# Two-layer model with convolution, differential attention and a feed-forward part

A Trainium2 kernel in Tile, and a series of changes to it. Each change is traced through the code, then its result is given.

Each of the two layers runs a mixing phase (a 31-tap gated convolution beside four heads of differential attention) and then a feed-forward phase, over 1024 tokens of width 1024. The mixing phase is written as Python generators that `Flow` resumes by estimated engine clocks; this fixes only the order in which instructions are emitted, and each `Ring` holds back the emission of a tile until the tile `bufs` places earlier has been freed. TensorE does products on operands split into a high and a low part (`prod`), VectorE and ScalarE evacuate PSUM, GpSimd does small sums and powers, and the SP queue moves data. Attention keeps unnormalised exponentials `e` with their row sums in `sm`, combines two maps in `comb`, multiplies by the values and normalises each head's row in `norm`. Semaphores and slot waits are derived from the tile accesses in emission order.

## The inputs

The reference program's inputs, by name, type and shape:

~~~text
x: float32 [1, 1024, 1024]
pre_mix_norm: float32 [2, 1024]
w_in: float32 [2, 1024, 2560]
conv_w: float32 [2, 31, 512]
conv_b: float32 [2, 512]
conv_ln_g: float32 [2, 512]
conv_ln_b: float32 [2, 512]
lambda_q1: float32 [2, 64]
lambda_k1: float32 [2, 64]
lambda_q2: float32 [2, 64]
lambda_k2: float32 [2, 64]
subln_g: float32 [2, 128]
w_out: float32 [2, 1024, 1024]
post_mix_norm: float32 [2, 1024]
pre_ffn_norm: float32 [2, 1024]
w_up: float32 [2, 1024, 5632]
ffn_conv_w: float32 [2, 3, 5632]
ffn_conv_b: float32 [2, 5632]
w_down: float32 [2, 2816, 1024]
post_ffn_norm: float32 [2, 1024]
~~~

## The kernel

This version passes the check below. Parts that the changes do not touch are left out, as marked.

~~~python
import heapq
import math
from collections import deque
from contextlib import ExitStack
import numpy as np
import concourse.bass as bass
from concourse import mybir
F32 = mybir.dt.float32
F32R = mybir.dt.float32r
AF = mybir.ActivationFunctionType
ALU = mybir.AluOpType
AX = mybir.AxisListType
PSUM = bass.MemoryType.PSUM
DRAM = bass.MemoryType.DRAM
P = 128
D = 1024
T = 1024
DEPTH = 2
HB = 512
NH = 4
HD = 64
CK = 31
DFF = 2816
NFT = DFF // P
EPS = 1e-6
NEG = -1.0e30
LAG = 2
G = 4
HOOK_A = 1
HOOK_B = 3
TAP_OFF = (0, 0, 0, 0)
YW = 1040
W_LAT = 3.5
MV_LAT = 3.5
ROPE = "dve"
WHOLE = (1, 2)
FILL = "c00 q00 c01 q01 c10 q10 c11 q11 c20 q20 c21 q21 c30 q30 c31 q31 w"
LASTORD = ((0,), (1,))
TAIL = 4
TAIL_END = 4
E_BUFS = 4
SEQ = "q0 a00 Q0 a01 c1 t0 f0 q1 a10 Q1 a11 c2 t1 f1 q2 a20 Q2 a21 c3 t2 f2 q3 a30 Q3 t3"
CB = ((9, 0, 1, 2), (0, 1, 2, 3))
_ORDER = [
    "x", "wmix", "wupd", "norms", "cw", "cvec", "lamv", "subg", "fw", "fb",
    "cos", "sin", "ident", "nmask",
]
class Flow:
    LAT = 0.2
    AHEAD = 0.25
    def __init__(self):
        self.clk = dict(pe=0.0, dve=0.0, act=0.0, pool=0.0)
        self.due, self.blocked, self.seen, self.n = [], {}, set(), 0
        self.fill, self.taps = deque(), deque()
    @property
    def now(self):
        return self.clk["pe"]
    def op(self, eng, cost, ready=0.0):
        t = max(self.clk[eng], self.now, ready) + cost
        self.clk[eng] = t
        return t + self.LAT
    def spawn(self, gen, t=0.0):
        self.n += 1
        heapq.heappush(self.due, (max(t, self.now), self.n, gen))
    def set(self, *key):
        self.seen.add(key)
        for gen in self.blocked.pop(key, ()):
            self.spawn(gen)
    def step(self, gen):
        w = next(gen, None)
        if w is None:
            return
        if isinstance(w, tuple):
            if w in self.seen:
                self.spawn(gen)
            else:
                self.blocked.setdefault(w, []).append(gen)
        else:
            self.spawn(gen, w)
    def advance(self, queue):
# ... lines 81 to 92 left out
        return False
    def add(self, queue, gen):
        queue.append([gen, None])
    def run(self):
# ... lines 97 to 113 left out
    def __init__(self, flow, bufs):
        self.flow, self.bufs, self.n, self.rel = flow, bufs, 0, {}
    def get(self):
        while True:
            i = self.n - self.bufs
            if i >= 0:
                t = self.rel.get(i)
                if t is None:
                    yield ("ring", id(self), i)
                    continue
                if t > self.flow.now:
                    yield t
                    continue
            self.n += 1
            return self.n - 1
    def free(self, i, t=0.0):
        self.rel[i] = t
        self.flow.set("ring", id(self), i)
def build(tc, ap, out):
    nc = tc.nc
    ve, se, po, pe, sy = nc.vector, nc.scalar, nc.gpsimd, nc.tensor, nc.sync
    f32 = lambda t: t.bitcast(F32)
    def mv(dst, src):
        sy.dma_start(f32(dst), f32(src))
    with ExitStack() as top:
        def pool(st, name, **kw):
            return st.enter_context(tc.tile_pool(name=name, **kw))
# ... lines 141 to 150 left out
        def const(name, shape, dt=F32):
            return cst.tile(shape, dt, tag=name, name=name)
        def load_x(src, tag="xr"):
            t = xs.tile([P, YW if tag == "y" else D], F32, tag=tag, name="xr", bufs=2 if tag == "y" else 1)[:, 0:D]
            sy.dma_start(t, src)
            return t
        def gvec(l, i):
            t = par.tile([P, 30 + T], F32, tag="gb", name=f"gb{l}_{i}")[:, 0:D]
            sy.dma_start(t, ap["norms"][l, i:i + 1].broadcast_to([P, D]))
            return t
# ... lines 161 to 163 left out
        ident = const("ident", [P, P])
        sy.dma_start(ident, ap["ident"])
        identr = const("identr", [P, P], mybir.dt.bfloat16)
        ve.tensor_copy(identr, ident)
        g_pre = gvec(0, 0)
        x0 += [first_x(1), first_x(2)]
        nmask = xs.tile([P, P], F32, tag="m0", name="nmask", bufs=4)
        sy.dma_start(nmask, ap["nmask"])
        nmaskr = const("nmaskr", [P, P], mybir.dt.bfloat16)
        ve.tensor_copy(nmaskr, nmask)
        cos = const("cosT", [P, 8, 8])
        sy.dma_start(cos, ap["cos"])
        sin = const("sinT", [P, 8, 8])
        sy.dma_start(sin, ap["sin"])
        negh = const("negh", [P, 8])
        ve.memset(negh, -0.5)
        def params(l):
            p = {}
            li = 0.8 - 0.6 * math.exp(-0.3 * l)
            def ptile(key, shape):
                return par.tile(shape, F32, tag=key, name=f"{key}{l}", bufs=1)
            cw = ptile("cw", [P, 4, CK])
            sy.dma_start(cw, ap["cw"][l])
            ve.tensor_scalar(cw, cw, 0.5, None, op0=ALU.mult)
            cws = ptile("cws", [P, 4, (CK + 1) // 2])
            ve.tensor_copy(cws[:, :, 0], cw[:, :, 0])
            cw2 = cw[:, :, 1:CK].rearrange("p c (m two) -> p c two m", two=2)
            ve.tensor_tensor(cws[:, :, 1:], cw2[:, :, 0], cw2[:, :, 1], op=ALU.add)
            cv = ptile("cv", [P, 3, 4])
            sy.dma_start(cv, ap["cvec"][l])
            hv = ptile("hv", [P, 2, 4])
            ve.tensor_scalar(hv, cv[:, 1:3, :], 0.5, None, op0=ALU.mult)
            sg = ptile("sg", [P, 1])
            sy.dma_start(sg, ap["subg"][l])
            ve.tensor_scalar(sg, sg, (1.0 - li) * math.sqrt(P), None, op0=ALU.mult)
            lv = xs.tile([P, 4, HD], F32, tag="m0", name="lv", bufs=4)
            sy.dma_start(lv, ap["lamv"][l:l + 1].broadcast_to([P, 4, HD]))
            ls = ptile("ls", [P, 2])
            ve.tensor_tensor(lv[:, 0:2, :], lv[:, 0:2, :], lv[:, 2:4, :], op=ALU.mult)
            ve.tensor_reduce(ls, lv[:, 0:2, :], axis=AX.X, op=ALU.add)
            se.activation(ls, ls, AF.Exp)
            nl = ptile("nl", [P, 1])
            ve.tensor_tensor(nl, ls[:, 1:2], ls[:, 0:1], op=ALU.subtract)
            ve.tensor_scalar(nl, nl, -li, None, op0=ALU.add)
            p.update(cw=cw, cws=cws, cv=cv, hv=hv, sg=sg, nl=nl)
            return p
        x1 = [[dr.tile([P, D], F32, tag=f"x1_{l}_{t}", name=f"x1_{l}_{t}") for t in range(8)] for l in range(DEPTH)]
        x2 = [[dr.tile([P, D], F32, tag=f"x2_{l}_{t}", name=f"x2_{l}_{t}") for t in range(8)] for l in range(DEPTH)]
        osp = [[[dr.tile([P, 2, HB], F32R, tag=f"os_{l}_{h}_{b}", name=f"os_{l}_{h}_{b}") for b in range(2)]
                for h in range(NH)] for l in range(DEPTH)]
        csp = [[dr.tile([P, 4, 4, P], F32, tag=f"cs_{l}_{b}", name=f"cs_{l}_{b}") for b in range(2)]
               for l in range(DEPTH)]
        def after(i, j):
            tc.add_manual_dep(i.ins, j.ins.name,
                              mybir.DependencyInfo(mybir.DependencyClass.NoSync, mybir.DependencyReason.DATA),
                              reason="order of slot use")
        def wload(wp, src, n, tag, bufs, eng=po, gate=None):
            raw = wpool.tile([P, 1024], F32, tag="raw", name="raw", bufs=2)
            sy.dma_start(raw[:, :n], src[:, :n])
            size = 768 if tag == "q" else 1024
            hi = wp.tile([P, size], F32R, tag=f"wh{tag}", name=f"wh{tag}", bufs=bufs)
            i = se.activation(hi[:, :n], raw[:, :n], AF.Copy)
            if gate is not None:
                after(i, gate)
            lo = wp.tile([P, size], F32R, tag=f"wl{tag}", name=f"wl{tag}", bufs=bufs)
            eng.tensor_tensor(lo[:, :n], raw[:, :n], f32(hi[:, :n]), op=ALU.subtract)
            return hi, lo
        def mm3(dst, terms):
            n = len(terms)
            for i, (a, b) in enumerate(terms):
                j = pe.matmul(dst, a, b, start=i == 0, stop=i == n - 1)
            return j
        def prod(ah, al, bh, bl):
            return [(ah, bh), (al, bh), (ah, bl)]
        def alloc_h(tag):
            return [hpool.tile([P, 2, 4, HB], F32R, tag=tag, name=f"{tag}_{g}") for g in range(2)]
        pows = []
        def rstd_from_sum(ss, scale):
            ve.tensor_scalar(ss, ss, scale, EPS, op0=ALU.mult, op1=ALU.add)
            r = xs.tile([P, 1], F32, tag="rs", name="rs", bufs=3)
            pows.append(po.tensor_tensor(r, ss, negh[:, 0:1], op=ALU.pow))
            return r
        def prenorm(trp, y, g, h, tt):
            xn = xs.tile([P, D], F32, tag="xn", name="xn", bufs=1)
            ss = xs.tile([P, 1], F32, tag="ss", name="ss", bufs=3)
            junk = xs.tile([P, D], mybir.dt.bfloat16, tag="m0", name="sqj", bufs=4)
# ... lines 250 to 253 left out
            for gi in range(2):
                pt = trp.tile([P, 4, P], F32, tag="tr", name="pt")
# ... lines 256 to 261 left out
        def hs(h, k, part, sl=slice(0, HB)):
            return h[k // 4][:, part, k % 4, sl]
        def first_half(ps, g, name):
            m0 = xs.tile([P, HB], F32, tag="m0", name=name, bufs=4)
            s2 = xs.tile([P, 2], F32, tag="s2", name="s2", bufs=6)
            ve.tensor_tensor(m0, ps, g, op=ALU.mult)
            se.activation(ps, ps, AF.Square, accum_out=s2[:, 0:1])
            return m0, s2
        def postnorm(ms, ps1, g, xsrc, dst, dh=1, spare=None):
            c0, c1 = (slice(0, HB), slice(HB, D)) if dh else (slice(HB, D), slice(0, HB))
            m0, s2 = ms
            if spare is None:
                y = xs.tile([P, YW], F32, tag="y", name="y", bufs=2)[:, 0:D]
# ... lines 275 to 280 left out
            ss = xs.tile([P, 1], F32, tag="ss", name="ss", bufs=3)
# ... lines 282 to 294 left out
        def behind(t, anchor):
            for i in late.pop(t, ()):
                after(i, anchor)
        for l in range(DEPTH):
            xres = xin if l == 0 else x2[l - 1]
            with ExitStack() as st:
                mx = pool(st, f"mx{l}", bufs=1, reuse_waits="tile")
                mw = pool(st, f"mw{l}", bufs=1, reuse_waits="tile")
                hh = (hA, hB)
                if l == 0:
# ... lines 305 to 308 left out
                bst = mx.tile([P, 8, 4, 6], F32, tag="bst", name="bst")
                fl = Flow()
                R = {k: Ring(fl, n) for k, n in dict(raw=2, q=4, w=2, mm=2, S=3, tr=2, o=1, m0=4, xr=1, xn=1,
                                                     e=E_BUFS, aT=2, osb=1).items()}
                dv = lambda n, k=0.07: k + n / 960
                ac = lambda n: 0.16 + n / 1400
                W, us, vs, qk, cats, ocount = {}, {}, {}, {}, {}, {}
                g_post = None
                def load(key, src, n, tag, gate=None):
                    ri = yield from R["raw"].get()
                    wi = yield from R[tag].get()
                    raw = wpool.tile([P, 1024], F32, tag="raw", name="raw", bufs=2)
                    sy.dma_start(raw[:, :n], src[:, :n])
                    fl.spawn(split(key, raw, n, tag, ri, wi, gate), fl.now + W_LAT)
                def split(key, raw, n, tag, ri, wi, gate):
                    size, bufs = (768, 4) if tag == "q" else (1024, 2)
                    hi = mw.tile([P, size], F32R, tag=f"wh{tag}", name=f"wh{tag}", bufs=bufs)
                    lo = mw.tile([P, size], F32R, tag=f"wl{tag}", name=f"wl{tag}", bufs=bufs)
                    i = se.activation(hi[:, :n], raw[:, :n], AF.Copy)
                    if gate is not None:
                        after(i, gate)
                    t = fl.op("act", ac(n))
                    po.tensor_tensor(lo[:, :n], raw[:, :n], f32(hi[:, :n]), op=ALU.subtract)
                    t = fl.op("pool", 0.1 + n / 470, t)
# ... lines 333 to 336 left out
                def loader():
# ... lines 338 to 347 left out
                    for i in range(4):
# ... lines 349 to 351 left out
                        else:
                            for j in range(2):
                                yield from load(("o", i, j), wt[:, j * HB:(j + 1) * HB], HB, "q")
                def mms(dst, terms, cost, need=None, free=None):
                    n = len(terms)
                    for k, three in enumerate(terms):
                        if need is not None and ("W", need(k)) not in fl.seen:
                            yield ("W", need(k))
                        for j, (a, b) in enumerate(three()):
                            mm = pe.matmul(dst, a, b, start=k + j == 0, stop=k == n - 1 and j == 2)
                        fl.op("pe", 3 * cost)
                        if free is not None:
                            free(k)
                        yield 0
                    return mm
                def conv_in(ct, b):
                    if b == 0:
                        if ct >= 2:
                            yield ("taps", ct - 2)
                        us[ct] = par.tile([P, 30 + T], F32, tag="gb", name="u")
                    for i in range(2):
                        im = yield from R["mm"].get()
                        ps = pmm.tile([P, HB], F32, tag="mm", name="pg" if i == 0 else "pa")
                        key = ("c", ct, i)
                        def three(k):
                            s = slice(k * P, (k + 1) * P)
                            w = W[key]
                            return prod(w[0][:, s], w[1][:, s], hs(hh[b], k, 0), hs(hh[b], k, 1))
# ... lines 380 to 386 left out
                def conv_gate(ct, b, ps, im):
                    tag = "e" if ct == 0 else "m0"
                    it = yield from R[tag].get()
                    if ct == 0:
                        tg = mx.tile([P, T], F32, tag="e", name="tg", bufs=E_BUFS)[:, 0:HB]
                    else:
                        tg = xs.tile([P, HB], F32, tag="m0", name="tg", bufs=4)
                    se.activation(tg, ps, AF.Tanh, scale=0.5)
                    t = fl.op("act", ac(HB))
                    R["mm"].free(im, t)
                    tgs[ct, b] = tg, tag, it
                    fl.set("tg", ct, b)
                def conv_out(ct, b, ps, im):
# ... lines 400 to 403 left out
                    if b == 0:
                        ve.memset(u[:, 0:30], 0.0)
                    ve.scalar_tensor_tensor(u[:, 30 + b * HB:30 + (b + 1) * HB], tg, 1.0, ps, op0=ALU.add, op1=ALU.mult)
                    t = fl.op("dve", dv(HB))
                    R["mm"].free(im, t)
                    R[tag].free(it, t)
                    fl.set("u", ct, b)
                    yield t
                def conv_taps(ct):
                    w = lambda k: p["cw"][:, ct, max(k, 0):max(k, 0) + 1]
                    wsum = lambda m: p["cws"][:, ct, m:m + 1]
                    bias = p["cv"][:, 0, ct:ct + 1]
                    NH2 = (CK + 1) // 2
                    yield ("u", ct, 0)
                    whole = ct in WHOLE
                    if whole:
                        yield ("u", ct, 1)
                    u = us[ct]
                    ev, od = (u.rearrange("p (n two) -> p two n", two=2)[:, i] for i in range(2))
                    scr = xs.tile([P, YW], F32, tag="y", name="scr", bufs=2)
                    xsum, bb = scr[:, 0:527], scr[:, 527:1040]
                    acc2 = None
                    for bs in ((0, 1),) if whole else ((0,), (1,)):
                        if bs == (1,):
                            yield ("u", ct, 1)
                        n0, n1 = bs[0] * 256, (bs[-1] + 1) * 256
                        c = dv(n1 - n0, 0.123)
                        l0 = n0 + 15 if n0 else 0
                        ve.tensor_tensor(xsum[:, l0:n1 + 15], ev[:, l0:n1 + 15], od[:, l0:n1 + 15], op=ALU.add)
                        fl.op("dve", c)
                        yield 0
                        if acc2 is None:
                            if ct > 0:
                                yield ("fin", ct - 1, 1)
                            acc2 = xs.tile([P, YW], F32, tag="y", name="acc", bufs=2)[:, 0:T].rearrange("p (a b) -> p a b", a=2)
                            accf = acc2.rearrange("p a b -> p (a b)").rearrange("p (n two) -> p two n", two=2)
                        b0 = n0 + 1 if n0 else 0
                        B, A, C = bb[:, b0:n1 + 1], accf[:, 0, n0:n1], accf[:, 1, n0:n1]
                        for m in range(NH2):
                            for dst, src, wk in ((A, ev[:, n0 + m:n1 + m], w(2 * m)),
                                                 (B, od[:, b0 - 1 + m:n1 + m], w(2 * m - 1)),
                                                 (C, xsum[:, n0 + m:n1 + m], wsum(m))):
                                if dst is B and m == 0:
                                    continue
                                if m == (1 if dst is B else 0):
                                    ve.tensor_scalar(dst, src, wk, None, op0=ALU.mult)
                                else:
                                    ve.scalar_tensor_tensor(dst, src, wk, dst, op0=ALU.mult, op1=ALU.add)
                                fl.op("dve", c)
                                yield 0
                        ve.scalar_tensor_tensor(C, A, bias, C, op0=ALU.subtract, op1=ALU.subtract)
                        fl.op("dve", c)
                        yield 0
                        ve.scalar_tensor_tensor(A, A, bias, bb[:, n0:n1], op0=ALU.add, op1=ALU.add)
                        fl.op("dve", c)
                        yield 0
                        ve.scalar_tensor_tensor(C, C, -1.0, bb[:, n0 + 1:n1 + 1], op0=ALU.mult, op1=ALU.subtract)
                        t = fl.op("dve", c)
                        yield 0
                        if bs[-1] == 1:
                            fl.set("taps", ct)
                        for b in bs:
                            fl.spawn(conv_fin(ct, b, acc2), t)
                def conv_fin(ct, b, acc2):
                    tag = "m0" if ct < 3 or b == 0 else "e"
                    im = yield from R[tag].get()
                    if tag == "m0":
                        tm = xs.tile([P, 4, P], F32, tag="m0", name="tm", bufs=4)
                    else:
                        tm = mx.tile([P, 8, P], F32, tag="e", name="tm", bufs=E_BUFS)[:, 0:4]
                    ip = yield from R["tr"].get()
                    pt = ptr.tile([P, 4, P], F32, tag="tr", name="ptc")
                    for j in range(4):
                        pe.transpose(pt[:, j], acc2[:, b, j * P:(j + 1) * P], ident)
                    t = fl.op("pe", 0.48)
                    if b == 1:
                        fl.set("fin", ct, 1)
                    yield t
                    se.activation(tm, pt, AF.Copy)
                    ta = fl.op("act", ac(HB))
                    sy.dma_start(csp[l][b][:, :, ct, :], tm)
                    R[tag].free(im, ta + MV_LAT)
                    yield ta
                    for j in range(4):
                        ve.bn_stats(bst[:, b * 4 + j, ct], pt[:, j])
                    t = fl.op("dve", 0.8)
                    R["tr"].free(ip, max(t, ta))
                    yield max(t, ta + MV_LAT)
                    fl.set("stats", ct, b)
                def qkv(h, b):
                    for tt in range(4):
                        im = yield from R["mm"].get()
                        pq = pmm.tile([P, 384], F32, tag="mm", name="pq")
                        ts = slice(tt * P, (tt + 1) * P)
                        def three(k):
                            s = slice((k % 2) * 384, (k % 2) * 384 + 384)
                            wh, wl, _ = W["q", h, k // 2]
                            return prod(hs(hh[b], k, 0, ts), hs(hh[b], k, 1, ts), wh[:, s], wl[:, s])
                        def free(k):
                            if b == 1 and tt == 3 and k % 2 == 1:
                                R["q"].free(W["q", h, k // 2][2], fl.now)
                        mm = yield from mms(pq, [lambda k=k: three(k) for k in range(8)], 0.16,
                                            lambda k: ("q", h, k // 2), free)
                        if h == 0 and b == 0:
                            anchors(2 + tt, mm)
                        fl.spawn(qkv_out(h, b, tt, pq, im), fl.now + 0.2)
                toks = {}
                def qkv_out(h, b, tt, pq, im):
                    if tt == 0:
                        ix = yield from R["xr"].get()
                        tok = xs.tile([P, 4, 4, HD], F32, tag="xr", name="tok", bufs=1)
# ... lines 515 to 517 left out
                        vs[h, b] = mx.tile([P, 4, 2, P], F32R, tag=f"v{b}", name=f"v{b}", bufs=2 - b)
# ... lines 519 to 532 left out
                def rope(h, b, tok, ix):
                    rp = ve if ROPE == "dve" else po
                    i1 = yield from R["m0"].get()
                    m1 = xs.tile([P, 4, 4, 16], F32, tag="m0", name="rp1", bufs=4)
                    i2 = yield from R["m0"].get()
                    m2 = xs.tile([P, 4, 4, 16], F32, tag="m0", name="rp2", bufs=4)
# ... lines 539 to 550 left out
                    if b == 0:
                        if h > 0:
                            yield ("S", h - 1, 7)
                        qk[h] = [mx.tile([P, T], F32R, tag=tag, name=tag) for tag in ("qs1", "qs2", "kk1", "kk2", "kl")]
                    elif ("qk", h, 0) not in fl.seen:
                        yield ("qk", h, 0)
                    for j in range(2):
                        ih = yield from R["m0"].get()
                        hi = xs.tile([P, HB], F32R, tag="m0", name="sth", bufs=4)
                        if j == 0:
                            il = yield from R["m0"].get()
                            lo = xs.tile([P, HB], F32R, tag="m0", name="stl", bufs=4)
                        ip = yield from R["tr"].get()
                        pt = ptr.tile([P, 4, P], F32, tag="tr", name="ptq")
                        for tt in range(4):
                            pe.transpose(pt[:, tt], tok[:, tt, 2 * j:2 * j + 2, :], ident)
                        t = fl.op("pe", 0.43)
                        fl.spawn(qk_out(h, b, j, pt.rearrange("p a b -> p (a b)"), ip, hi, ih,
                                        *((lo, il) if j == 0 else (None, None))), t)
                    R["xr"].free(ix, t)
                def qk_out(h, b, j, ptf, ip, hi, ih, lo, il):
                    q1, q2, k1, k2, kl = qk[h]
                    hsl = slice(b * HB, (b + 1) * HB)
                    se.activation(hi, ptf, AF.Copy, scale=0.125 if j == 0 else 1.0)
                    t = fl.op("act", ac(HB))
                    yield t
                    if j == 0:
                        ve.scalar_tensor_tensor(lo, ptf, 0.125, f32(hi), op0=ALU.mult, op1=ALU.subtract)
                        t = fl.op("dve", dv(HB), t)
                    else:
                        ve.tensor_tensor(kl[:, hsl], ptf, f32(hi), op=ALU.subtract)
                        t = fl.op("dve", dv(HB), t)
                    if j == 0:
                        mv(q1[0:64, hsl], hi[0:64])
                        mv(q2[64:128, hsl], hi[64:128])
                        mv(q1[64:128, hsl], lo[0:64])
                        mv(q2[0:64, hsl], lo[64:128])
                        R["m0"].free(il, t + MV_LAT)
                    else:
                        mv(k1[0:64, hsl], hi[0:64])
                        mv(k1[64:128, hsl], hi[0:64])
                        mv(k2[64:128, hsl], hi[64:128])
                        mv(k2[0:64, hsl], hi[64:128])
                    R["m0"].free(ih, t + MV_LAT)
                    R["tr"].free(ip, t)
                    yield t + MV_LAT
                    fl.set("qkh", h, b, j)
                    if ("qkh", h, b, 1 - j) in fl.seen:
                        fl.set("qk", h, b)
                def attn(h, b):
# ... lines 601 to 607 left out
                    for qb in range(4 * b, 4 * b + 4):
# ... lines 609 to 611 left out
                        for qs, kk, r0 in ((q1, k1, 0), (q2, k2, 64)):
                            ie = yield from R["e"].get()
                            e = mx.tile([P, T], F32, tag="e", name="e", bufs=E_BUFS)
                            pcs = []
                            for c0 in range(0, nk, HB):
                                w = min(HB, nk - c0)
                                iS = yield from R["S"].get()
                                S = pS.tile([P, HB], F32, tag="S", name="S")[:, 0:w]
                                diag = c0 + w == nk
                                cs = slice(c0, c0 + w)
                                pe.matmul(S, qs[:, qsl], kk[:, cs], start=True, stop=False)
                                pe.matmul(S, qs[r0:r0 + 64, qsl], kl[r0:r0 + 64, cs], start=False, stop=not diag)
                                if diag:
                                    pe.matmul(S[:, w - P:w], identr, nmaskr, start=False, stop=True)
                                t = fl.op("pe", 2 * max(0.107, w / 2400) + (0.06 if diag else 0))
                                pcs.append((S, c0, w, iS))
                            fl.spawn(soft(h, qb, pcs, e, ie, both, grp), t)
                        fl.set("S", h, qb)
                def soft(h, qb, pcs, e, ie, both, grp):
                    mv_ = mx.tile([P, 2], F32, tag="mxv", name="mxv", bufs=6)
                    for j, (S, c0, w, iS) in enumerate(pcs):
                        ve.tensor_reduce(mv_[:, j:j + 1], S, axis=AX.X, op=ALU.max, negate=True)
                        t = fl.op("dve", dv(w))
                    if len(pcs) == 2:
                        yield t - fl.LAT
                        ve.tensor_tensor(mv_[:, 0:1], mv_[:, 0:1], mv_[:, 1:2], op=ALU.min)
                        t = fl.op("dve", 0.07)
                    yield t
                    sm = mx.tile([P, 3], F32, tag="sm", name="sm", bufs=8)
                    for j, (S, c0, w, iS) in enumerate(pcs):
                        se.activation(e[:, c0:c0 + w], S, AF.Exp, bias=mv_[:, 0:1], accum_out=sm[:, j:j + 1])
                        t = fl.op("act", ac(w) + 0.09)
                        R["S"].free(iS, t)
                    both.append((e, ie, sm, len(pcs)))
                    if len(pcs) == 2:
                        po.tensor_tensor(sm[:, 0:1], sm[:, 0:1], sm[:, 1:2], op=ALU.add)
                        t = fl.op("pool", 0.15, t)
                    if len(both) == 1:
                        po.tensor_tensor(sm[:, 2:3], sm[:, 0:1], p["nl"], op=ALU.mult)
                        fl.op("pool", 0.15, t)
                    if len(both) == 2:
                        yield t
                        yield from comb(h, qb, both, grp)
                def comb(h, qb, both, grp):
                    nk = (qb + 1) * P
                    (a, ia, sa, n), (e2, i2, s2, _) = both
                    c = mx.tile([P, 1], F32, tag="c", name="c", bufs=6)
                    ve.reciprocal(c, s2[:, 0:1])
                    yield fl.op("dve", 0.08) - fl.LAT
                    ve.tensor_tensor(c, c, sa[:, 2:3], op=ALU.mult)
                    yield fl.op("dve", 0.07) - fl.LAT
                    ve.scalar_tensor_tensor(a[:, 0:nk], e2[:, 0:nk], c, a[:, 0:nk], op0=ALU.mult, op1=ALU.add)
                    t = fl.op("dve", dv(nk, 0.13))
                    R["e"].free(i2, t)
                    yield t
                    if qb > 0:
                        if ("T", h, qb - 1) not in fl.seen:
                            yield ("T", h, qb - 1)
                    chunks = []
                    nkt = qb + 1
                    for c0 in range(0, nkt, 4):
                        n4 = min(4, nkt - c0)
                        ip = yield from R["tr"].get()
                        pt = ptr.tile([P, 4, P], F32, tag="tr", name="pta")
                        for j in range(n4):
                            pe.transpose(pt[:, j], a[:, (c0 + j) * P:(c0 + j + 1) * P], ident)
                        t = fl.op("pe", 0.107 * n4)
                        fl.spawn(evac(h, qb, c0, n4, pt, ip), t)
                    R["e"].free(ia, t)
                    fl.set("T", h, qb)
                    fl.spawn(values(h, qb, sa, grp), t)
                aTs = {}
                def evac(h, qb, c0, n4, pt, ip):
                    ia = yield from R["aT"].get()
                    aT = mx.tile([P, 2, 4, P], F32R, tag="aT", name="aT", bufs=2)
                    se.activation(aT[:, 0, 0:n4], pt[:, 0:n4], AF.Copy)
                    t = fl.op("act", ac(n4 * P))
                    yield t
                    ve.tensor_tensor(aT[:, 1, 0:n4], pt[:, 0:n4], f32(aT[:, 0, 0:n4]), op=ALU.subtract)
                    t = fl.op("dve", dv(n4 * P), t)
                    R["tr"].free(ip, t)
                    yield t
                    aTs[h, qb, c0] = aT, ia
                    fl.set("aT", h, qb, c0)
                def values(h, qb, sa, grp):
                    v = [vs[h, 0], vs[h, 1]] if qb >= 4 else [vs[h, 0]]
                    if qb > 0 and ("O", h, qb - 1) not in fl.seen:
                        yield ("O", h, qb - 1)
                    nkt = qb + 1
                    for c0 in range(0, nkt, 4):
                        if ("aT", h, qb, c0) not in fl.seen:
                            yield ("aT", h, qb, c0)
                        if c0 == 0:
                            io = yield from R["o"].get()
                            o = pO.tile([P, 2, P], F32, tag="o", name="o")
# ... lines 707 to 717 left out
                    yield t
                    qi = qb % G
                    if qi == 0:
                        grp[1] = yield from R["osb"].get()
                        grp[0] = (mx.tile([P, G, P], F32, tag="osb", name="osb"),
                                  mx.tile([P, G], F32, tag="oss", name="oss", bufs=2),
                                  mx.tile([P, G], F32, tag="ep", name="ep", bufs=2))
                    osb, oss, ep = grp[0]
                    se.activation(osb[:, qi], o[:, 1], AF.Copy)
                    t = fl.op("act", 0.16)
                    yield t
                    ve.tensor_tensor(osb[:, qi], o[:, 0], osb[:, qi], op=ALU.add)
                    t = fl.op("dve", 0.2, t)
                    yield t
                    se.activation(o[:, 1], osb[:, qi], AF.Square, accum_out=oss[:, qi:qi + 1])
                    t = fl.op("act", 0.3)
                    R["o"].free(io, t)
                    po.tensor_tensor(ep[:, qi:qi + 1], sa[:, 0:1], sa[:, 0:1], op=ALU.mult)
                    fl.op("pool", 0.2)
                    if qi == G - 1:
                        yield t
                        yield from norm(h, qb // G, grp)
                def norm(h, b, grp):
                    osb, oss, ep = grp[0]
                    po.tensor_scalar(ep, ep, EPS * P, None, op0=ALU.mult)
                    po.tensor_tensor(ep, ep, oss, op=ALU.add)
                    po.tensor_tensor(ep, ep, negh[:, 0:G], op=ALU.pow)
                    yield fl.op("pool", 1.6)
                    for qi in range(G):
                        se.activation(osb[:, qi], osb[:, qi], AF.Copy, scale=ep[:, qi:qi + 1])
                        t = fl.op("act", 0.29)
                    yield t
                    io = yield from R["xn"].get()
                    onT = xs.tile([P, 2, HB], F32R, tag="xn", name="onT", bufs=1)
                    ip = yield from R["tr"].get()
                    pt = ptr.tile([P, G, P], F32, tag="tr", name="pto")
# ... lines 754 to 769 left out
                def conv_ln(b):
# ... lines 771 to 774 left out
                    if b == 0:
                        rel.append(("xr", (yield from R["xr"].get())))
                        c01 = xs.tile([P, 2, HB], F32, tag="xr", name="lnc", bufs=1)
# ... lines 778 to 780 left out
                        c23 = xs.tile([P, 2, HB], F32, tag="xn", name="lnc2", bufs=1)
                        cs += [c23[:, 0], c23[:, 1]]
                        sy.dma_start(c23, csp[l][b][:, 2:4].rearrange("p a b c -> p a (b c)"))
                    else:
                        cs = []
                        for i in range(2):
                            rel.append(("e", (yield from R["e"].get())))
                            c2 = mx.tile([P, 2, HB], F32, tag="e", name="lnc", bufs=E_BUFS)
# ... lines 789 to 792 left out
                    mr = mx.tile([P, 4, 2], F32, tag="mr", name="mr", bufs=2)
                    vr = mx.tile([P, 4], F32, tag="vr", name="vr", bufs=2)
# ... lines 795 to 807 left out
                    for ct in range(4):
                        if b == 0:
                            iz = [("m0", (yield from R["m0"].get()))]
                            z = xs.tile([P, HB], F32, tag="m0", name="z", bufs=4)
                            iz.append(("m0", (yield from R["m0"].get())))
                            th = xs.tile([P, HB], F32, tag="m0", name="th", bufs=4)
                        else:
                            iz = [("aT", (yield from R["aT"].get()))]
                            zt = mx.tile([P, 2, HB], F32, tag="aT", name="lnz", bufs=2)
                            z, th = zt[:, 0], zt[:, 1]
                        ip = yield from R["tr"].get()
                        pt = ptr.tile([P, 4, P], F32, tag="tr", name="ptn")
# ... lines 820 to 823 left out
                    for tag, i in rel:
                        R[tag].free(i, t)
                def swish(ct, b, ptf, ip, z, th, iz):
                    gs, bs = p["hv"][:, 0, ct:ct + 1], p["hv"][:, 1, ct:ct + 1]
                    cat = cats[b]
# ... lines 829 to 843 left out
                def load_o(b):
                    for ct in range(4):
                        yield ("ln", ct, b)
                    for h in range(NH):
                        if ("norm", h, b) not in fl.seen:
                            yield ("norm", h, b)
                        mv(cats[b][1][:, :, h], osp[l][h][b])
                        t = fl.now
                    yield t + MV_LAT
                    fl.set("cat", b)
                m0s = {}
                def wout_a():
# ... lines 856 to 859 left out
                    for tt in range(4):
                        im = yield from R["mm"].get()
                        ps = pmm.tile([P, HB], F32, tag="mm", name="pw")
                        ts = slice(tt * P, (tt + 1) * P)
                        def key(k):
                            i = k // 2
                            return ("o", i) if i % 2 == 0 else ("o", i, k % 2)
                        def three(k):
                            wh, wl, _ = W[key(k)]
                            s = slice((k % 2) * HB, (k % 2 + 1) * HB) if k // 2 % 2 == 0 else slice(0, HB)
                            return prod(hs(cats[0], k, 0, ts), hs(cats[0], k, 1, ts), wh[:, s], wl[:, s])
                        yield from mms(ps, [lambda k=k: three(k) for k in range(8)], 0.2135, key)
                        fl.spawn(wout_half(tt, ps, im), fl.now + 0.2)
                def wout_half(tt, ps, im):
                    yield from R["m0"].get()
                    m0s[tt] = first_half(ps, g_post[:, 0:HB], "m0")
                    t = fl.op("dve", dv(HB))
                    t = fl.op("act", ac(HB) + 0.1, t)
                    R["mm"].free(im, t)
                    yield t
                def anchors(j, mm):
                    for t in range(4, 8):
                        if CB[l][t - 4] == j:
                            behind(t, mm)
# ... lines 884 to 903 left out
                def wout(dh, bs):
# ... lines 905 to 915 left out
                    for b in bs:
                        if dh == 1 and b == 0:
                            hA2 = alloc_h("hA")
                        for tt in range(4):
                            t = b * 4 + tt
                            ps = pmm.tile([P, HB], F32, tag="mm", name="pw")
# ... lines 922 to 935 left out
            with ExitStack() as st:
                fw_ = pool(st, f"fw{l}", bufs=1, reuse_waits="tile")
                fp = pool(st, f"ff{l}", bufs=1, reuse_waits="tile")
                wu = ap["wupd"][l]
                fw = fp.tile([P, 2 * NFT, 3], F32, tag="fw", name="fw")
                sy.dma_start(fw, ap["fw"][l])
                fb = fp.tile([P, 2 * NFT], F32, tag="fb", name="fb")
                sy.dma_start(fb, ap["fb"][l])
                halo = fp.tile([P, 2 * NFT, 2], F32, tag="halo", name="halo")
# ... lines 945 to 947 left out
                for b in range(2):
                    f = [fp.tile([P, 2, HB], F32R, tag="f", name="f", bufs=14) for _ in range(14)]
                    for i in range(2):
                        t = hpool.tile([P, 4, 2, HB], F32R, tag="hB", name="fx")
                        f += [t[:, j] for j in range(4)]
                    for i in range(NFT):
                        accs = []
                        for mt in (i, NFT + i):
                            wh, wl = wload(fw_, wu[2 * i + (mt >= NFT)], 1024, "w", 4)
                            ps = pmm.tile([P, HB], F32, tag="mm", name="pu")
# ... lines 958 to 963 left out
                            acc = fp.tile([P, HB], F32, tag="uw", name="acc", bufs=4)
# ... lines 965 to 990 left out
                    if b == 1 and l + 1 == DEPTH:
                        spx, spy = (hpool.tile([P, 4, D], F32, tag="hA", name=n) for n in ("xlast", "ylast"))
                        for tt in range(4):
                            sy.dma_start(spx[:, tt], x1[l][4 + tt])
                    for dh in range(2):
                        pss = [pS.tile([P, HB], F32, tag="S", name="pd") for _ in range(3)]
                        pss.append(pO.tile([P, HB], F32, tag="o", name="pd"))
# ... lines 998 to 1026 left out
def layout(a):
# ... lines 1028 to 1031 left out
    wi, wo, wu, wd = a["w_in"], a["w_out"], a["w_up"], a["w_down"]
    def stat(w, c0):
        return w[:, c0:c0 + P].reshape(8, P, P).transpose(1, 0, 2).reshape(P, 1024)
    wm = np.zeros((DEPTH, 32, P, 1024), f)
# ... lines 1036 to 1072 left out
def kernel(**inputs):
# ... lines 1074 to 1079 left out
    for name in _ORDER:
        v = lay[name]
        arrays[f"in_{name}"] = v
        ap[name] = nc.dram_tensor(f"in_{name}", v.shape, F32, kind="ExternalInput").ap()
    out = nc.dram_tensor("out_0", (T, D), F32, kind="ExternalOutput").ap()
# ... lines 1085 to 1089 left out
~~~

## The check

Each version is built for the chip and then run in the instruction-level simulator with its race detector on. The run must end, and the outputs must be finite and agree with the reference within bounds. A version can fail by a data race (a PSUM bank conflict among them), a semaphore race, a deadlock, NaN or inf, wrong values, a read of memory that it has not written, or a refusal by the build. The simulator fills memory that was never written with NaN and refuses most reads of bytes that still belong to an earlier tile. Tile gives a tile its slot at its first write; tiles of one tag take their slots in the order in which the code first writes them, while other ready work may be reordered; a deadlock over slots is found when the kernel is built.

## Change 1, to the kernel above

~~~diff
--- before.py
+++ after.py
@@ -32,7 +32,7 @@
 YW = 1040
 W_LAT = 3.5
 MV_LAT = 3.5
-ROPE = "dve"
+ROPE = "pool"
 WHOLE = (1, 2)
 FILL = "c00 q00 c01 q01 c10 q10 c11 q11 c20 q20 c21 q21 c30 q30 c31 q31 w"
 LASTORD = ((0,), (1,))
@@ -47,7 +47,7 @@
 ]
 class Flow:
     LAT = 0.2
-    AHEAD = 0.25
+    AHEAD = 0.04
     def __init__(self):
         self.clk = dict(pe=0.0, dve=0.0, act=0.0, pool=0.0)
         self.due, self.blocked, self.seen, self.n = [], {}, set(), 0
@@ -483,12 +483,11 @@
                     ta = fl.op("act", ac(HB))
                     sy.dma_start(csp[l][b][:, :, ct, :], tm)
                     R[tag].free(im, ta + MV_LAT)
-                    yield ta
                     for j in range(4):
                         ve.bn_stats(bst[:, b * 4 + j, ct], pt[:, j])
                     t = fl.op("dve", 0.8)
                     R["tr"].free(ip, max(t, ta))
-                    yield max(t, ta + MV_LAT)
+                    yield ta + MV_LAT
                     fl.set("stats", ct, b)
                 def qkv(h, b):
                     for tt in range(4):
@@ -577,16 +576,14 @@
                     if j == 0:
                         ve.scalar_tensor_tensor(lo, ptf, 0.125, f32(hi), op0=ALU.mult, op1=ALU.subtract)
                         t = fl.op("dve", dv(HB), t)
-                    else:
-                        ve.tensor_tensor(kl[:, hsl], ptf, f32(hi), op=ALU.subtract)
-                        t = fl.op("dve", dv(HB), t)
-                    if j == 0:
                         mv(q1[0:64, hsl], hi[0:64])
                         mv(q2[64:128, hsl], hi[64:128])
                         mv(q1[64:128, hsl], lo[0:64])
                         mv(q2[0:64, hsl], lo[64:128])
                         R["m0"].free(il, t + MV_LAT)
                     else:
+                        ve.tensor_tensor(kl[:, hsl], ptf, f32(hi), op=ALU.subtract)
+                        t = fl.op("dve", dv(HB), t)
                         mv(k1[0:64, hsl], hi[0:64])
                         mv(k1[64:128, hsl], hi[0:64])
                         mv(k2[64:128, hsl], hi[64:128])
@@ -628,7 +625,7 @@
                             fl.spawn(soft(h, qb, pcs, e, ie, both, grp), t)
                         fl.set("S", h, qb)
                 def soft(h, qb, pcs, e, ie, both, grp):
-                    mv_ = mx.tile([P, 2], F32, tag="mxv", name="mxv", bufs=6)
+                    mv_ = mx.tile([P, 2], F32, tag="mxv", name="mxv", bufs=8)
                     for j, (S, c0, w, iS) in enumerate(pcs):
                         ve.tensor_reduce(mv_[:, j:j + 1], S, axis=AX.X, op=ALU.max, negate=True)
                         t = fl.op("dve", dv(w))
@@ -637,7 +634,7 @@
                         ve.tensor_tensor(mv_[:, 0:1], mv_[:, 0:1], mv_[:, 1:2], op=ALU.min)
                         t = fl.op("dve", 0.07)
                     yield t
-                    sm = mx.tile([P, 3], F32, tag="sm", name="sm", bufs=8)
+                    sm = mx.tile([P, 3], F32, tag="sm", name="sm", bufs=12)
                     for j, (S, c0, w, iS) in enumerate(pcs):
                         se.activation(e[:, c0:c0 + w], S, AF.Exp, bias=mv_[:, 0:1], accum_out=sm[:, j:j + 1])
                         t = fl.op("act", ac(w) + 0.09)
@@ -728,10 +725,11 @@
                     yield t
                     ve.tensor_tensor(osb[:, qi], o[:, 0], osb[:, qi], op=ALU.add)
                     t = fl.op("dve", 0.2, t)
-                    yield t
-                    se.activation(o[:, 1], osb[:, qi], AF.Square, accum_out=oss[:, qi:qi + 1])
+                    R["o"].free(io, t)
+                    yield t
+                    junk = mx.tile([P, P], mybir.dt.bfloat16, tag="ojk", name="ojk", bufs=1)
+                    se.activation(junk, osb[:, qi], AF.Square, accum_out=oss[:, qi:qi + 1])
                     t = fl.op("act", 0.3)
-                    R["o"].free(io, t)
                     po.tensor_tensor(ep[:, qi:qi + 1], sa[:, 0:1], sa[:, 0:1], op=ALU.mult)
                     fl.op("pool", 0.2)
                     if qi == G - 1:
~~~

The change moves the rope arithmetic to `po`, cuts `AHEAD` to 0.04, drops one yield in `conv_fin`, regroups `qk_out`, enlarges `mxv` and `sm`, and sends the Square output to a bf16 `junk` tile. Two things are to be checked: whether every reader of `o` is issued before `R["o"].free(io, t)`, and whether the new emission order leaves slot first-writes free of a cyclic wait.

`values` reads the PSUM tile `o` twice: ScalarE copies `o[:, 1]` into `osb[:, qi]`, then VectorE adds `o[:, 0]`. The Square now reads `osb[:, qi]` and writes `junk`, so `o` has no accessor behind the add. `R["o"].free(io, t)` stands directly after that add, and the one-slot ring hands out the next `o` only then.

`AHEAD` and the dropped yield shift when a generator resumes; `Ring.get` still blocks until the tile `bufs` back has been freed. In `conv_fin` the `tr` slot is freed behind the four `ve.bn_stats`, in `qk_out` the `m0` slots behind the `mv` calls. The slot waits of these rings therefore point backwards in code order and close no circle. `mxv` has no ring, but each `soft` holds one of four `e` slots and `mxv` has eight; `sm` rises from 8 to 12. `ojk` has one slot and no ring, but the Square is the only accessor of each `junk`, so the next Square waits for an earlier ScalarE instruction.

`kl` keeps its write in the `else` branch. `tok`, `m1` and `m2` come from `xs`, a pool in which `load_x` has a DMA fill a tile, so they lie in SBUF, where `po` may work.

Verdict: it passes the check.

Result: the version passed the check.

## Change 2, to the kernel above

~~~diff
--- before.py
+++ after.py
@@ -637,18 +637,17 @@
                         ve.tensor_tensor(mv_[:, 0:1], mv_[:, 0:1], mv_[:, 1:2], op=ALU.min)
                         t = fl.op("dve", 0.07)
                     yield t
-                    sm = mx.tile([P, 3], F32, tag="sm", name="sm", bufs=8)
+                    sm = mx.tile([P, 3], F32, tag="sm", name="sm", bufs=12)
                     for j, (S, c0, w, iS) in enumerate(pcs):
                         se.activation(e[:, c0:c0 + w], S, AF.Exp, bias=mv_[:, 0:1], accum_out=sm[:, j:j + 1])
                         t = fl.op("act", ac(w) + 0.09)
                         R["S"].free(iS, t)
                     both.append((e, ie, sm, len(pcs)))
-                    if len(pcs) == 2:
-                        po.tensor_tensor(sm[:, 0:1], sm[:, 0:1], sm[:, 1:2], op=ALU.add)
-                        t = fl.op("pool", 0.15, t)
                     if len(both) == 1:
+                        if len(pcs) == 2:
+                            po.tensor_tensor(sm[:, 0:1], sm[:, 0:1], sm[:, 1:2], op=ALU.add)
                         po.tensor_tensor(sm[:, 2:3], sm[:, 0:1], p["nl"], op=ALU.mult)
-                        fl.op("pool", 0.15, t)
+                        fl.op("pool", 0.4, t)
                     if len(both) == 2:
                         yield t
                         yield from comb(h, qb, both, grp)
~~~

The change gives `sm` twelve slots and moves the `po` addition of `sm[:, 1:2]` into `sm[:, 0:1]` under `len(both) == 1`. Two things are to be checked: whether `s2[:, 0:1]` holds the sum over all pieces when `comb` takes its reciprocal, and whether `sa[:, 0:1]` is complete before the product with `p["nl"]` and the later use in `ep`.

For `qb` 4 to 7 the `c0` loop makes two pieces: `soft` accumulates the first 512 keys into `sm[:, 0:1]` and the rest into `sm[:, 1:2]`. The first `soft` of a pair appends to `both` and sees `len(both) == 1`; the second sees 2 and goes on to `comb`. The addition now stands under the first condition, so it runs for one tile of the two. `comb` unpacks the other as `s2` and issues `ve.reciprocal(c, s2[:, 0:1])` with column 1 never added.

The first tile is summed on `po` ahead of the product with `p["nl"]` and of the square into `ep`. The addition writes `sm[:, 0:1]` and the other two read it, so both are ordered behind it and `sa` is complete.

At `qb` 7 the missing piece spans keys 512 to 1023. `c` becomes `nl`·`sa`/`s2` with too small a divisor, and it multiplies only `e2`. `norm` cancels a factor common to a whole row, not one on a single map, so rows from 512 on weight the second map too heavily: finite but wrong.

Verdict: it gives wrong values.

Result: the version gave wrong values.

~~~text
output 0 (1, 1024, 1024): relative error 2.329e-02 (under 2e-2 is asked for); farthest at (0, 1013, 607): -7.042105197906494 for -5.612543106079102
~~~

## Change 3, to the kernel above

This one passes the check and is taken as given; a later change starts from it.

~~~diff
--- before.py
+++ after.py
@@ -33,6 +33,8 @@
 W_LAT = 3.5
 MV_LAT = 3.5
 ROPE = "dve"
+SUB_A = 0
+SUB_Q = 0
 WHOLE = (1, 2)
 FILL = "c00 q00 c01 q01 c10 q10 c11 q11 c20 q20 c21 q21 c30 q30 c31 q31 w"
 LASTORD = ((0,), (1,))
@@ -175,6 +177,10 @@
         sy.dma_start(cos, ap["cos"])
         sin = const("sinT", [P, 8, 8])
         sy.dma_start(sin, ap["sin"])
+        negi = const("negi", [P, P], F32R)
+        ve.tensor_scalar(negi, ident, -1.0, None, op0=ALU.mult)
+        neg8i = const("neg8i", [P, P], F32R)
+        ve.tensor_scalar(neg8i, ident, -8.0, None, op0=ALU.mult)
         negh = const("negh", [P, 8])
         ve.memset(negh, -0.5)
         def params(l):
@@ -314,6 +320,11 @@
                 ac = lambda n: 0.16 + n / 1400
                 W, us, vs, qk, cats, ocount = {}, {}, {}, {}, {}, {}
                 g_post = None
+                def turn(dst, src, j, more):
+                    if more:
+                        pe.matmul(dst, src, ident, start=j == 0, stop=False, is_transpose=True)
+                    else:
+                        pe.transpose(dst, src, ident)
                 def load(key, src, n, tag, gate=None):
                     ri = yield from R["raw"].get()
                     wi = yield from R[tag].get()
@@ -563,7 +574,7 @@
                         ip = yield from R["tr"].get()
                         pt = ptr.tile([P, 4, P], F32, tag="tr", name="ptq")
                         for tt in range(4):
-                            pe.transpose(pt[:, tt], tok[:, tt, 2 * j:2 * j + 2, :], ident)
+                            turn(pt[:, tt], tok[:, tt, 2 * j:2 * j + 2, :], tt, 0)
                         t = fl.op("pe", 0.43)
                         fl.spawn(qk_out(h, b, j, pt.rearrange("p a b -> p (a b)"), ip, hi, ih,
                                         *((lo, il) if j == 0 else (None, None))), t)
@@ -574,7 +585,15 @@
                     se.activation(hi, ptf, AF.Copy, scale=0.125 if j == 0 else 1.0)
                     t = fl.op("act", ac(HB))
                     yield t
-                    if j == 0:
+                    if SUB_Q:
+                        pe.matmul(ptf, neg8i if j == 0 else negi, hi, start=False, stop=True, skip_group_check=True)
+                        yield fl.op("pe", HB / 2400)
+                        if j == 0:
+                            se.activation(lo, ptf, AF.Copy, scale=0.125)
+                        else:
+                            se.activation(kl[:, hsl], ptf, AF.Copy)
+                        t = fl.op("act", ac(HB))
+                    elif j == 0:
                         ve.scalar_tensor_tensor(lo, ptf, 0.125, f32(hi), op0=ALU.mult, op1=ALU.subtract)
                         t = fl.op("dve", dv(HB), t)
                     else:
@@ -674,7 +693,7 @@
                         ip = yield from R["tr"].get()
                         pt = ptr.tile([P, 4, P], F32, tag="tr", name="pta")
                         for j in range(n4):
-                            pe.transpose(pt[:, j], a[:, (c0 + j) * P:(c0 + j + 1) * P], ident)
+                            turn(pt[:, j], a[:, (c0 + j) * P:(c0 + j + 1) * P], j, 0)
                         t = fl.op("pe", 0.107 * n4)
                         fl.spawn(evac(h, qb, c0, n4, pt, ip), t)
                     R["e"].free(ia, t)
@@ -687,8 +706,14 @@
                     se.activation(aT[:, 0, 0:n4], pt[:, 0:n4], AF.Copy)
                     t = fl.op("act", ac(n4 * P))
                     yield t
-                    ve.tensor_tensor(aT[:, 1, 0:n4], pt[:, 0:n4], f32(aT[:, 0, 0:n4]), op=ALU.subtract)
-                    t = fl.op("dve", dv(n4 * P), t)
+                    if SUB_A:
+                        pe.matmul(pt[:, 0:n4], negi, aT[:, 0, 0:n4], start=False, stop=True, skip_group_check=True)
+                        yield fl.op("pe", max(0.107, n4 * P / 2400))
+                        se.activation(aT[:, 1, 0:n4], pt[:, 0:n4], AF.Copy)
+                        t = fl.op("act", ac(n4 * P))
+                    else:
+                        ve.tensor_tensor(aT[:, 1, 0:n4], pt[:, 0:n4], f32(aT[:, 0, 0:n4]), op=ALU.subtract)
+                        t = fl.op("dve", dv(n4 * P), t)
                     R["tr"].free(ip, t)
                     yield t
                     aTs[h, qb, c0] = aT, ia
~~~

## Change 4, on top of change 3

~~~diff
--- before.py
+++ after.py
@@ -33,8 +33,8 @@
 W_LAT = 3.5
 MV_LAT = 3.5
 ROPE = "dve"
-SUB_A = 0
-SUB_Q = 0
+SUB_A = 1
+SUB_Q = 1
 WHOLE = (1, 2)
 FILL = "c00 q00 c01 q01 c10 q10 c11 q11 c20 q20 c21 q21 c30 q30 c31 q31 w"
 LASTORD = ((0,), (1,))
~~~

The change sets `SUB_A` and `SUB_Q` to 1, so the low parts come from a `start=False` matmul onto the transposed PSUM tile followed by a ScalarE copy. Two things are to be checked: whether `neg8i` and the 0.125 scale together yield the intended `lo`, and whether the written-bits of every transposed block of `pt` are set when that matmul runs.

For `j == 0`, `hi` is the rounded 0.125·x. `neg8i` carries -8 on its diagonal, so adding its product to x leaves x − 8·hi, and `scale=0.125` gives 0.125·x − hi. For `j == 1`, `negi` gives x − hi. The arithmetic is right wherever the matmul adds.

`pt` is `[P, 4, P]` in F32: 4 × 128 × 4 = 2048 bytes, one PSUM bank. `more` is 0, so each block is its own `pe.transpose`, started afresh. The Trainium skill's PSUM page says that such a first matmul clears the written-bits of the whole bank on the quadrants it writes, and sets those of its own columns. Block 3's transpose thus clears blocks 0 to 2; only columns 384 to 511 stay set.

The `start=False` matmul over 512 columns adds there and overwrites columns 0 to 383. In three token tiles of four `lo` becomes −hi, and `kl` likewise; in `evac` three blocks of a four-block chunk get a low part that cancels their high part. `skip_group_check=True`, by its name, turns off a check of accumulation groups, and scores and values come out wrong.

Verdict: it gives wrong values.

Result: the version gave wrong values.

~~~text
output 0 (1, 1024, 1024): relative error 9.599e-01 (under 2e-2 is asked for); farthest at (0, 373, 380): 6.228219985961914 for -20.190654754638672
~~~

## Change 5, on top of change 1

~~~diff
--- before.py
+++ after.py
@@ -31,9 +31,9 @@
 TAP_OFF = (0, 0, 0, 0)
 YW = 1040
 W_LAT = 3.5
-MV_LAT = 3.5
+MV_LAT = 2.5
 ROPE = "pool"
-WHOLE = (1, 2)
+WHOLE = (0, 1, 2)
 FILL = "c00 q00 c01 q01 c10 q10 c11 q11 c20 q20 c21 q21 c30 q30 c31 q31 w"
 LASTORD = ((0,), (1,))
 TAIL = 4
@@ -410,7 +410,7 @@
                     fl.set("u", ct, b)
                     yield t
                 def conv_taps(ct):
-                    w = lambda k: p["cw"][:, ct, max(k, 0):max(k, 0) + 1]
+                    w = lambda k: p["cw"][:, ct, k:k + 1]
                     wsum = lambda m: p["cws"][:, ct, m:m + 1]
                     bias = p["cv"][:, 0, ct:ct + 1]
                     NH2 = (CK + 1) // 2
@@ -432,34 +432,39 @@
                         ve.tensor_tensor(xsum[:, l0:n1 + 15], ev[:, l0:n1 + 15], od[:, l0:n1 + 15], op=ALU.add)
                         fl.op("dve", c)
                         yield 0
+                        b0 = n0 + 1 if n0 else 0
+                        B = bb[:, b0:n1 + 1]
+                        for m in range(1, NH2):
+                            src = od[:, b0 - 1 + m:n1 + m]
+                            if m == 1:
+                                ve.tensor_scalar(B, src, w(1), None, op0=ALU.mult)
+                            else:
+                                ve.scalar_tensor_tensor(B, src, w(2 * m - 1), B, op0=ALU.mult, op1=ALU.add)
+                            fl.op("dve", c)
+                            yield 0
                         if acc2 is None:
                             if ct > 0:
                                 yield ("fin", ct - 1, 1)
                             acc2 = xs.tile([P, YW], F32, tag="y", name="acc", bufs=2)[:, 0:T].rearrange("p (a b) -> p a b", a=2)
                             accf = acc2.rearrange("p a b -> p (a b)").rearrange("p (n two) -> p two n", two=2)
-                        b0 = n0 + 1 if n0 else 0
-                        B, A, C = bb[:, b0:n1 + 1], accf[:, 0, n0:n1], accf[:, 1, n0:n1]
+                        y0, y1 = accf[:, 0, n0:n1], accf[:, 1, n0:n1]
                         for m in range(NH2):
-                            for dst, src, wk in ((A, ev[:, n0 + m:n1 + m], w(2 * m)),
-                                                 (B, od[:, b0 - 1 + m:n1 + m], w(2 * m - 1)),
-                                                 (C, xsum[:, n0 + m:n1 + m], wsum(m))):
-                                if dst is B and m == 0:
-                                    continue
-                                if m == (1 if dst is B else 0):
-                                    ve.tensor_scalar(dst, src, wk, None, op0=ALU.mult)
-                                else:
-                                    ve.scalar_tensor_tensor(dst, src, wk, dst, op0=ALU.mult, op1=ALU.add)
-                                fl.op("dve", c)
-                                yield 0
-                        ve.scalar_tensor_tensor(C, A, bias, C, op0=ALU.subtract, op1=ALU.subtract)
-                        fl.op("dve", c)
+                            src = ev[:, n0 + m:n1 + m]
+                            if m == 0:
+                                ve.tensor_scalar(y0, src, w(0), None, op0=ALU.mult)
+                            else:
+                                ve.scalar_tensor_tensor(y0, src, w(2 * m), y0, op0=ALU.mult, op1=ALU.add)
+                            fl.op("dve", c)
+                            yield 0
+                        ve.scalar_tensor_tensor(y1, y0, bias, bb[:, n0 + 1:n1 + 1], op0=ALU.subtract, op1=ALU.add)
+                        ve.scalar_tensor_tensor(y0, y0, bias, bb[:, n0:n1], op0=ALU.add, op1=ALU.add)
+                        fl.op("dve", 2 * c)
                         yield 0
-                        ve.scalar_tensor_tensor(A, A, bias, bb[:, n0:n1], op0=ALU.add, op1=ALU.add)
-                        fl.op("dve", c)
-                        yield 0
-                        ve.scalar_tensor_tensor(C, C, -1.0, bb[:, n0 + 1:n1 + 1], op0=ALU.mult, op1=ALU.subtract)
-                        t = fl.op("dve", c)
-                        yield 0
+                        for m in range(NH2):
+                            ve.scalar_tensor_tensor(y1, xsum[:, n0 + m:n1 + m], wsum(m), y1, op0=ALU.mult,
+                                                    op1=ALU.add if m else ALU.subtract)
+                            t = fl.op("dve", c)
+                            yield 0
                         if bs[-1] == 1:
                             fl.set("taps", ct)
                         for b in bs:
@@ -630,7 +635,6 @@
                         ve.tensor_reduce(mv_[:, j:j + 1], S, axis=AX.X, op=ALU.max, negate=True)
                         t = fl.op("dve", dv(w))
                     if len(pcs) == 2:
-                        yield t - fl.LAT
                         ve.tensor_tensor(mv_[:, 0:1], mv_[:, 0:1], mv_[:, 1:2], op=ALU.min)
                         t = fl.op("dve", 0.07)
                     yield t
@@ -640,25 +644,25 @@
                         t = fl.op("act", ac(w) + 0.09)
                         R["S"].free(iS, t)
                     both.append((e, ie, sm, len(pcs)))
-                    if len(pcs) == 2:
-                        po.tensor_tensor(sm[:, 0:1], sm[:, 0:1], sm[:, 1:2], op=ALU.add)
-                        t = fl.op("pool", 0.15, t)
                     if len(both) == 1:
+                        if len(pcs) == 2:
+                            po.tensor_tensor(sm[:, 0:1], sm[:, 0:1], sm[:, 1:2], op=ALU.add)
                         po.tensor_tensor(sm[:, 2:3], sm[:, 0:1], p["nl"], op=ALU.mult)
-                        fl.op("pool", 0.15, t)
+                        fl.op("pool", 0.4, t)
                     if len(both) == 2:
                         yield t
                         yield from comb(h, qb, both, grp)
                 def comb(h, qb, both, grp):
                     nk = (qb + 1) * P
                     (a, ia, sa, n), (e2, i2, s2, _) = both
+                    if n == 2:
+                        ve.tensor_tensor(s2[:, 0:1], s2[:, 0:1], s2[:, 1:2], op=ALU.add)
+                        fl.op("dve", 0.13)
                     c = mx.tile([P, 1], F32, tag="c", name="c", bufs=6)
                     ve.reciprocal(c, s2[:, 0:1])
-                    yield fl.op("dve", 0.08) - fl.LAT
                     ve.tensor_tensor(c, c, sa[:, 2:3], op=ALU.mult)
-                    yield fl.op("dve", 0.07) - fl.LAT
                     ve.scalar_tensor_tensor(a[:, 0:nk], e2[:, 0:nk], c, a[:, 0:nk], op0=ALU.mult, op1=ALU.add)
-                    t = fl.op("dve", dv(nk, 0.13))
+                    t = fl.op("dve", 0.3 + dv(nk, 0.13))
                     R["e"].free(i2, t)
                     yield t
                     if qb > 0:
~~~

The change lowers `MV_LAT`, adds 0 to `WHOLE`, reorders the `conv_taps` arithmetic around `B`, `y0` and `y1`, and splits the two-piece softmax sums between `soft` and `comb`. Two things are to be checked: whether `y1` ends with the same signed terms as the former `C`, and whether `sa` and `s2` each receive their second piece exactly once before use.

The former `C` was Σ`wsum(m)`·`xsum`, then (A − bias) − C, then −C − `bb[n+1]`: in total Σ − A + bias − `bb[n+1]`. Now `y1` starts as (`y0` − bias) + `bb[n+1]`, issued before `y0` takes its own bias. At `m` 0 it becomes `wsum(0)`·`xsum` − `y1`, and 15 further terms are added: the same signed sum. `w` is called with 0, 2m and 2m − 1 for `m` from 1, never a negative index. With 0 in `WHOLE`, `conv_taps(0)` waits for `("u", ct, 1)`, covers 0 to 512 once, sets `"taps"` and spawns both `conv_fin`. `B` lies in `scr`, so issuing it ahead of the `("fin", ct - 1, 1)` wait takes no new slot.

In `soft` the first tile of a pair sees `len(both) == 1` and gets its second column added on `po` ahead of the product with `p["nl"]`. The second tile skips that branch; `comb` adds `s2[:, 1:2]` when `n == 2`, in front of `ve.reciprocal`. Both tiles of one `qb` have equally many pieces, so each is summed exactly once. Every printed use of `MV_LAT` is a `Flow` time; the real waits follow the accesses.

Verdict: it passes the check.

Result: the version passed the check.

## Change 6, on top of change 5

~~~diff
--- before.py
+++ after.py
@@ -655,14 +655,13 @@
                 def comb(h, qb, both, grp):
                     nk = (qb + 1) * P
                     (a, ia, sa, n), (e2, i2, s2, _) = both
-                    if n == 2:
-                        ve.tensor_tensor(s2[:, 0:1], s2[:, 0:1], s2[:, 1:2], op=ALU.add)
-                        fl.op("dve", 0.13)
                     c = mx.tile([P, 1], F32, tag="c", name="c", bufs=6)
                     ve.reciprocal(c, s2[:, 0:1])
+                    yield fl.op("dve", 0.08) - fl.LAT
                     ve.tensor_tensor(c, c, sa[:, 2:3], op=ALU.mult)
+                    yield fl.op("dve", 0.07) - fl.LAT
                     ve.scalar_tensor_tensor(a[:, 0:nk], e2[:, 0:nk], c, a[:, 0:nk], op0=ALU.mult, op1=ALU.add)
-                    t = fl.op("dve", 0.3 + dv(nk, 0.13))
+                    t = fl.op("dve", dv(nk, 0.13))
                     R["e"].free(i2, t)
                     yield t
                     if qb > 0:
@@ -729,11 +728,10 @@
                     yield t
                     ve.tensor_tensor(osb[:, qi], o[:, 0], osb[:, qi], op=ALU.add)
                     t = fl.op("dve", 0.2, t)
+                    yield t
+                    se.activation(o[:, 1], osb[:, qi], AF.Square, accum_out=oss[:, qi:qi + 1])
+                    t = fl.op("act", 0.3)
                     R["o"].free(io, t)
-                    yield t
-                    junk = mx.tile([P, P], mybir.dt.bfloat16, tag="ojk", name="ojk", bufs=1)
-                    se.activation(junk, osb[:, qi], AF.Square, accum_out=oss[:, qi:qi + 1])
-                    t = fl.op("act", 0.3)
                     po.tensor_tensor(ep[:, qi:qi + 1], sa[:, 0:1], sa[:, 0:1], op=ALU.mult)
                     fl.op("pool", 0.2)
                     if qi == G - 1:
~~~

The change removes the `s2` addition from `comb`, restores two yields there, and writes the Square output back to `o[:, 1]`, freeing the `o` ring afterwards. Two things are to be checked: whether `s2[:, 0:1]` covers both pieces when `ve.reciprocal` reads it, and whether `o[:, 1]` is no longer needed when the Square overwrites it.

In the version it starts from, `soft` adds column 1 of `sm` into column 0 only under `len(both) == 1`, which is the tile that `comb` unpacks as `sa`. The second tile, `s2`, got its sum from the `ve.tensor_tensor` under `if n == 2:` in `comb`, and the diff deletes that line. For `qb` 4 to 7 there are two pieces, so `ve.reciprocal(c, s2[:, 0:1])` reads a sum over keys 0 to 511 alone; at `qb` 7 keys 512 to 1023 are absent from it.

`o[:, 1]` is read by the Copy into `osb[:, qi]`, and `o[:, 0]` by the add. The Square reads `osb[:, qi]` and overwrites `o[:, 1]` after both, and `R["o"].free(io, t)` follows it. That place holds.

With `s2` short, `c` = `nl`·`sa`/`s2` is too large in magnitude. It multiplies only `e2`, so the scaling in `norm`, which removes a factor shared by a whole row, leaves the false ratio between the maps. Output rows from 512 on are finite and wrong.

Verdict: it gives wrong values.

Result: the version gave wrong values.

~~~text
output 0 (1, 1024, 1024): relative error 2.329e-02 (under 2e-2 is asked for); farthest at (0, 1013, 607): -7.042104721069336 for -5.612543106079102
~~~
